# Transformer block with gated two-branch attention and squared-ReLU feed-forward layer

A Trainium2 kernel in raw Bass, and a series of changes to it. Each change is traced through the code, then its result is given.

The sync engine streams weight slabs through a ring of four `w_raw` buffers; the scalar engine copies each into a high part, the low part is formed by subtraction, and the tensor engine multiplies the high and low parts. Attention runs in 32 steps of two units each, over scores, maxima, exponentials, transposes and value products, while the gate products are issued in between. The feed-forward layer runs in eight chunks: up slabs give squared-ReLU rows, and seven block products of a Strassen-type scheme accumulate in PSUM banks 0 to 5. In the first seven chunks the vector engine adds each product into `common` or `sums`; in the last chunk it scales by `r2`, and the sync engine stores `sums`. The engines are ordered by counted semaphores such as `product_done`, `sum_read`, `t_ready`, `b_lo_ready` and `out_ready`; all but the last of these have thresholds computed from the chunk number.

## The inputs

The reference program's inputs, by name, type and shape:

~~~text
x: float32 [1, 512, 1024]
rel_bias: float32 [32, 16]
g_mix: float32 [1, 1024]
w_in: float32 [1, 1024, 4352]
b_gate: float32 [1, 2048]
q_norm_a: float32 [1, 64]
k_norm_a: float32 [1, 64]
q_norm_b: float32 [1, 64]
k_norm_b: float32 [1, 64]
sinks: float32 [1, 8]
w_branch_a: float32 [1, 512, 1024]
w_branch_b: float32 [1, 512, 1024]
w_out: float32 [1, 1024, 1024]
g_ffn: float32 [1, 1024]
w_ff1: float32 [1, 1024, 4096]
w_ff2: float32 [1, 4096, 1024]
~~~

## The kernel

This version passes the check below. Parts that the changes do not touch are left out, as marked.

~~~python
import numpy as np
import concourse.bass as bass
from concourse import mybir
from contextlib import ExitStack
D, S, HD, DFF = 1024, 512, 64, 4096
P = 128
KT = D // P
QT = S // P
NBUCKET, MAXDIST, WINDOW = 32, 2048, 128
EPS = 1e-6
MASK = -1e30
NH = 16
N_QKV, N_GATE, N_BRANCH, N_OUT = 18, 16, 8, 8
G_GATE = N_QKV
G_BRANCH = G_GATE + N_GATE
G_OUT = G_BRANCH + N_BRANCH
G_FF = G_OUT + N_OUT
CHUNKS, TILES = 8, 4
N_FF = CHUNKS * TILES
G_DOWN = G_FF + N_FF
N_SLABS = G_DOWN + N_FF
LATE = G_BRANCH + 2
AHEAD = 7
RAW, WS = 4, 2
FIRST = 2
WARM_UP = 10
QKV_KIND = ["k", "q", "q", "v", "q", "v", "q", "v"] + ["k", "q"] * 4 + ["v"] * 2
QKV_TILE = [0, 1, 2, 0, 3, 1, 4, 2] + [5, 9, 6, 10, 7, 11, 8, 12] + [3, 4]
FIRST_A = 8
Y_B, Y_A = 1, 9
C_MIX, C_FFN, C_BGATE, C_NORM, C_SINK, N_PAR = 0, 8, 16, 32, 36, 44
T_A, T_B, N_TAB = 0, 640, 1024
B11, B12, B21, B22 = range(4)
PRODUCTS = 7
X_BANK, Z_BANK, Y_BANK = 0, 2, 4
BANK_OF = [X_BANK, Z_BANK, Y_BANK, X_BANK, Z_BANK, Y_BANK, Z_BANK]
READ_LAST = [3, 6, 5, 0, 1, 2, 4]
OPENS = (0, 1, 2)
SUM_OF = [None, 1, 3, 0, 3, 1, 2]
SLOT = [0, 1, 2, 3, 0, 1, 2]
FREED_BY = [4, 5, 6, 3, 0, 1, 2]
U_ORDER = [0, 4, 1, 2, 3, 5, 6]
T_UNITS, B_UNITS = (1, 2, 4, 6), (0, 3, 5)
STEPS = 4 * NH // 2
def norm_column(slab):
    return C_NORM + (0 if slab < FIRST_A else 2) + (QKV_KIND[slab] == "q")
def build(nc, x_t, slabs, params, table, onehot, tab_dram, out):
    F32, R = mybir.dt.float32, mybir.dt.float32r
    ALU, ACT = mybir.AluOpType, mybir.ActivationFunctionType
    ctx = ExitStack()
    with ctx:
        def sb(name, shape, dt):
            return ctx.enter_context(nc.sbuf_tensor(name, shape, dt))
        def two(name, shape):
            at = nc.sbuf_base
            first = sb(name, shape, R)
            return first, nc.alloc_sbuf_tensor_at(name + "_again", shape, F32, offset=at)
        def sem(name):
            return ctx.enter_context(nc.semaphore(name))
# ... lines 60 to 79 left out
        bank = [ctx.enter_context(nc.psum_tensor(f"bank{i}", [P, 512], F32)) for i in range(8)]
        xsq = [store[:, j, :] for j in (8, 9, 10, 11)]
        x_sum = store[:, 12, :]
        r_inv_sq = store[:, 11, :]
        r_root, r_root_sq = store[:, 6, :], store[:, 10, :]
        sq, mean_sq = [store[:, j, :] for j in (14, 3)], [store[:, j, :] for j in (15, 0)]
        root, root_sq = [store[:, j, :] for j in (8, 1)], [store[:, j, :] for j in (7, 2)]
        fix = store[:, 9, :]
        pre = [store[:, 13, :], store[:, 5, :]]
        sq_hi, sq_lo = [pt_hi[:, j, :] for j in (0, 1)], [pt_lo[:, j, :] for j in (0, 2)]
        pre_v = store[:, 10, :]
        tab = bias_m[0:NH, 0:2, :].rearrange("p a n -> p (a n)")
        hot = probs[0:NBUCKET + 1, 0:2, :].rearrange("p a n -> p (a n)")
        tabw = probs[0:NBUCKET + 1, 2, 0:NH]
        tmp_a, tmp_b = probs[:, 0, :], probs[:, 1, :]
        def flat(block):
            return block.rearrange("p a n -> p (a n)")
        v_block = [v_parts[:, j, :, :, :].rearrange("p t a d -> p (t a d)") for j in range(5)]
        raw_b = [flat(bias_m[:, 0:2, :]), flat(bias_m[:, 2:4, :]),
                 flat(qk_hi_again[:, 8:10, :]), flat(qk_hi_again[:, 10:12, :])]
        t_1, t_2 = flat(qk_lo_again[:, 8:10, :]), flat(qk_lo_again[:, 10:12, :])
        unit_from = [raw_b[B11], t_2, t_1, raw_b[B21], raw_b[B12], raw_b[B22], t_2]
        unit_hi = v_block[0:4]
        unit_lo = [v_block[4], flat(pt_hi[:, 0:2, :]), flat(pt_hi[:, 2:4, :]), flat(pt_lo[:, 0:2, :])]
        u_raw = probs
        def u_block(row, part):
            return u_raw[:, row:row + 3:2, S // 2 * part:S // 2 * (part + 1)]
        def halves(tile):
            return tile.rearrange("p (a n) -> p a n", a=2)
        a11, a12, a21, a22 = u_block(0, 0), u_block(1, 0), u_block(0, 1), u_block(1, 1)
        s_2, s_3 = halves(x_lo_again[:, 7, :]), halves(x_hi_again[:, 7, :])
        s_4 = halves(y_both[:, :])
        u_from = [a11, s_2, a21, a12, s_3, s_4, a22]
        sums = [[store[:, 2 * j + m, :] for m in range(2)] for j in range(4)]
        common = [pt_lo_again[:, 2 + m, :] for m in range(2)]
        x1_rows = store[:, 8:16, :].rearrange("p (t a) n -> p t (a n)", a=2)
        ms2, r2 = softmax[:, 0, 0:QT], softmax[:, 1, 0:QT]
        arrived = [sem(f"slab_arrived{i}") for i in range(RAW)]
        x_arrived = [sem(f"x_arrived{i}") for i in range(KT)]
        par_arrived = sem("par_arrived")
        tab_arrived = sem("tab_arrived")
        tab_stored = sem("tab_stored")
        bias_arrived = [sem(f"bias_arrived{i}") for i in range(4)]
        out_stored = sem("out_stored")
        const_ready, ident_ready = sem("const_ready"), sem("ident_ready")
        par_ready = sem("par_ready")
        w_hi_ready, w_lo_ready = sem("w_hi_ready"), sem("w_lo_ready")
        slab_done = sem("slab_done")
        acc_read = sem("acc_read")
        x_hi_ready, x_lo_ready = sem("x_hi_ready"), sem("x_lo_ready")
        xsq_ready, xsum_ready = sem("xsq_ready"), sem("xsum_ready")
        first_arrived = [sem("first_arrived0"), sem("first_arrived1")]
        first_ready = sem("first_ready")
        rest_ready = sem("rest_ready")
        ms_done, ms_ready, r_root_ready, r_ready = (sem(n) for n in ("ms_done", "ms_ready", "r_root_ready", "r_ready"))
# ... lines 135 to 162 left out
        def qk_count(slab):
            return sum(kind != "v" for kind in QKV_KIND[:slab])
        def v_count(slab):
            return sum(kind == "v" for kind in QKV_KIND[:slab])
        def read(g):
            return g - N_QKV + 1
        def acc(g):
            return bank[(0, 1, 2, 6, 7)[g % 5]]
        def is_v(g):
            return QKV_KIND[g] == "v"
        N_QK, N_V = qk_count(N_QKV), v_count(N_QKV)
        def key_tiles(i, qt):
            return QT - 1 - qt, min(2, qt + 1) if i < 8 else qt + 1
        HEADS = [slice(0, HD), slice(HD, P)]
        def units(step):
            p, qt = step // QT, QT - 1 - step % QT
            return [(2 * step + e, 2 * p + e, e, qt) for e in range(2)]
        def slot(u):
            return (u % 4) ^ 2
        def reversed_tiles(i, qt):
            k0, nk = key_tiles(i, qt)
            return slice(P * k0, P * (k0 + nk))
        def scores_at(i, e, qt):
            at = S // 2 if (qt % 2 == 0 if i < 8 else qt == 0) else 0
            return bank[3 + e][:, at:at + P * key_tiles(i, qt)[1]]
        def score_steps(step):
            if STEPS // 2 <= step and step % QT < 2:
                return (step,)
            return (step, step + 1) if step % 2 == 0 else ()
        def q_tile(i):
            return (1 + i // 2) if i < 8 else (Y_A + i // 2 - 4)
        def k_tile(i):
            return 0 if i < 8 else 5 + i // 2 - 4
        def y_tile(p):
            return (Y_B + p) if p < 4 else (Y_A + p - 4)
        def branch_banks(n):
            return (bank[3], bank[1]) if n % 2 else (bank[0], bank[4])
        def y_bank(e):
            return bank[2] if e else bank[7]
        def y_part(i):
            return store[0:HD, 14 + i % 2, :] if i < NH - 4 else bias_m[0:HD, i % 2, :]
        def unit_count(k, c):
            return c * PRODUCTS + (k + 1)
        def u_count(k, c):
            return c * PRODUCTS + (U_ORDER.index(k) + 1)
        def product_count(k, m, c):
            return c * (2 * PRODUCTS) + (2 * PRODUCTS + 2 * k + m + 1)
        def freed_count(k, c):
            return product_count(FREED_BY[k], 1, c) - (2 * PRODUCTS if FREED_BY[k] >= k else 0)
        def sum_at(k, m):
            return common[m] if k == 0 else sums[SUM_OF[k]][m]
        def tokens(j, m):
            return m + 2 * (j // 2)
        def x1_part(j, m):
            return store[:, 8 + 2 * tokens(j, m) + j % 2, :]
        def load_first(engine, g):
            engine.dma_start(w_raw[:, g, 0:FIRST * P], slabs[g][:, 0:FIRST * P]).then_inc(first_arrived[g], 16)
        def load_rest(engine, g):
            engine.dma_start(w_raw[:, g, FIRST * P:D], slabs[g][:, FIRST * P:D]).then_inc(arrived[g], 16)
        block = ctx.enter_context(nc.Block())
        @block.sync
        def _(sp):
            def load_slab(g):
                if g >= RAW:
                    if g < RAW + 2:
                        sp.wait_ge(first_ready, g - RAW + 1)
                        sp.wait_ge(rest_ready, g - RAW + 1)
                    else:
                        sp.wait_ge(w_lo_ready, g - RAW)
                sp.dma_start(w_raw[:, g % RAW, :], slabs[g]).then_inc(arrived[g % RAW], 16)
            def load_bias(i):
                if i >= 4:
                    sp.wait_ge(max_ready, 8 * (i // 2 - 1))
                else:
                    sp.wait_ge(tab_stored, 16)
                at, n = (T_B, 2 * P) if i < 8 else (T_A, S)
                src = bass.AP(tensor=tab_dram.tensor, offset=i * N_TAB + at, ap=[[1, P], [1, n]])
                sp.dma_start(bias_m[:, i % 4, 0:n], src).then_inc(bias_arrived[i % 4], 16)
            sp.dma_start(par[:, :], params).then_inc(par_arrived, 16)
            for k in range(KT):
                sp.dma_start(store[:, k, :], x_t[k]).then_inc(x_arrived[k], 16)
            load_first(sp, 1)
            load_rest(sp, 1)
            sp.dma_start(hot, onehot).then_inc(tab_arrived, 16)
            sp.dma_start(tabw[0:NBUCKET, :], table).then_inc(tab_arrived, 16)
            def load_down(b, src):
                sp.dma_start(raw_b[b], src).then_inc(b_arrived[b], 16)
            def slab_of(c, g):
                if isinstance(c, int):
                    return slabs[c * TILES + g]
                at = sp.snap(c * TILES + g)
                return slabs[bass.ds(at, 1)].rearrange("a p n -> (a p) n")
            for g in range(2, G_FF + AHEAD):
                if g == 16:
                    sp.wait_ge(tab_copied, 2)
                    sp.dma_start(tab_dram, tab).then_inc(tab_stored, 16)
                if g == 17:
                    for i in range(4):
                        load_bias(i)
                if g >= G_GATE + 7 and (g - G_GATE - 3) % 2 == 0 and g - G_GATE - 3 < NH:
                    load_bias(g - G_GATE - 3)
                    load_bias(g - G_GATE - 2)
                if G_BRANCH + 6 <= g < G_OUT + 6:
                    n = g - G_BRANCH - 6
                    sp.wait_ge(acc_read, read(G_BRANCH + n))
                    sp.dma_start(store[:, n, :], x_t[n]).then_inc(x2_arrived[n], 16)
                if G_OUT + 5 <= g < G_OUT + 9:
                    if g == G_OUT + 5:
                        sp.wait_ge(max_ready, 2 * STEPS)
                        sp.wait_ge(slab_done, G_OUT)
                    b = (B11, B12, B22, B21)[g - G_OUT - 5]
                    load_down(b, slabs[G_DOWN + b])
                load_slab(g)
            def load_up(j, c):
                src = slab_of(c, G_FF + j)
                sp.wait_ge(w_lo_ready, c * TILES + (G_FF + j - RAW))
                sp.dma_start(w_raw[:, (G_FF + j) % RAW, :], src).then_inc(arrived[(G_FF + j) % RAW], 16)
            def reload(b, k, c):
                src = slab_of(c, G_DOWN + TILES + b)
                sp.wait_ge(product_done, product_count(k, 1, c))
                load_down(b, src)
            def loads(c, ups):
                for j in ups:
                    load_up(j, c)
                reload(B11, 2, c)
                reload(B12, 4, c)
                reload(B22, 5, c)
                reload(B21, 5, c)
            with sp.Fori(0, CHUNKS - 2) as c:
                loads(c, range(AHEAD, AHEAD + TILES))
            loads(CHUNKS - 2, [AHEAD])
            for n, (j, m) in enumerate((j, m) for j in (0, 3, 1, 2) for m in range(2)):
                sp.wait_ge(out_ready, n + 1)
                sp.dma_start(out[tokens(j, m)][:, S * (j % 2):S * (j % 2 + 1)], sums[j][m]).then_inc(out_stored, 16)
            sp.wait_ge(out_stored, 16 * 8)
        @block.gpsimd
        def _(pool):
            pool.memset(ident[:, :], 0.0).then_inc(ident_ready, 1)
            pool.wait_ge(ident_ready, 1)
            pool.affine_select(out=ident[:, :], in_=ident[:, :], compare_op=ALU.not_equal, fill=1.0,
                               base=0, pattern=[[-1, P]], channel_multiplier=1).then_inc(ident_ready, 1)
            def split_lo(g, count, lots=1):
                pool.wait_ge(w_hi_ready, count)
                pool.tensor_tensor(w_lo[:, g % WS, :], w_raw[:, g % RAW, :],
                                   w_hi[:, g % WS, :].bitcast(F32), ALU.subtract).then_inc(w_lo_ready, lots)
            def qk_split_lo(g):
                t, n = QKV_TILE[g], qk_count(g)
                pool.wait_ge(qk_hi_ready, n + 1)
                pool.tensor_tensor(qk_lo[:, t, :], pre[n % 2], qk_hi[:, t, :].bitcast(F32),
                                   ALU.subtract).then_inc(qk_lo_ready, 1)
# ... lines 313 to 318 left out
            def y_lo(p):
                pool.wait_ge(y_hi_ready, p + 1)
                pool.tensor_tensor(qk_lo[:, y_tile(p), :], y_both[:, :], qk_hi[:, y_tile(p), :].bitcast(F32),
                                   ALU.subtract).then_inc(y_lo_ready, 1)
# ... lines 323 to 339 left out
            def zero(n):
                pool.wait_ge(x1t_done, n + 1)
                pool.wait_ge(x1_lo_ready, n + 1)
                pool.memset(store[:, n, :], 0.0).then_inc(zero_ready, 1)
            for n in range(LATE + 2 + N_OUT, G_FF + 3):
                split_lo(n, n + 3)
# ... lines 346 to 348 left out
            def up_lo(j, c):
                split_lo(G_FF + j, c * TILES + (G_FF + j + 3))
            def down_lo(k, c):
                pool.wait_ge(unit_hi_ready, unit_count(k, c))
                pool.tensor_tensor(unit_lo[SLOT[k]], unit_from[k], unit_hi[SLOT[k]].bitcast(F32),
                                   ALU.subtract).then_inc(b_lo_ready, 1)
            def chunk_lows(c, last=False):
                down_lo(0, c)
                up_lo(3, c)
# ... lines 358 to 365 left out
        def _(act):
            def split_hi(g, c=0):
                act.wait_ge(arrived[g % RAW], 16 * (g // RAW + 1) + c * (16 * TILES // RAW))
                if g >= WS:
                    act.wait_ge(slab_done, c * TILES + (g - WS + 1))
                act.activation(w_hi[:, g % WS, :], w_raw[:, g % RAW, :], ACT.Copy).then_inc(w_hi_ready, 1)
            def hi_part(g, part, loaded):
                act.wait_ge(loaded, 16)
                act.activation(w_hi[:, g, part], w_raw[:, g, part], ACT.Copy).then_inc(w_hi_ready, 1)
# ... lines 375 to 388 left out
            for k in range(KT):
                if k == 3:
                    split_hi(2)
                if k > 4:
                    act.wait_ge(xsum_ready, k - 4)
                act.activation(xsq[k % 4] if k else x_sum, store[:, k, :], ACT.Square).then_inc(xsq_ready, 1)
            def qkv_square(g):
                n = qk_count(g)
# ... lines 397 to 407 left out
            def qkv_hi(g):
                n, t = qk_count(g), QKV_TILE[g]
                act.wait_ge(pre_ready, n + 1)
                act.activation(qk_hi[:, t, :], pre[n % 2], ACT.Copy).then_inc(qk_hi_ready, 1)
            def v_hi(g):
                act.wait_ge(vt_done, v_count(g) + 1)
                act.activation(v_parts[:, QKV_TILE[g], :, 0::2, :],
                               bank[5][:, :].rearrange("p (t e d) -> p t e d", t=QT, e=2),
                               ACT.Copy).then_inc(v_hi_ready, 1)
# ... lines 417 to 457 left out
            def probs_t_hi(step):
                for u, i, e, qt in units(step):
                    keys = reversed_tiles(i, qt)
                    act.wait_ge(pt_done, u + 1)
                    act.activation(pt_hi[:, slot(u), keys], bank[5 + e][:, keys], ACT.Copy).then_inc(pt_hi_ready, 1)
            def gate(n):
                for j in (n, 8 + n):
                    act.wait_ge(acc_read, read(G_GATE + j))
                    act.activation(store[:, j, :], store[:, j, :], ACT.Sigmoid,
                                   bias=par[:, C_BGATE + j:C_BGATE + j + 1]).then_inc(gate_ready, 1)
# ... lines 468 to 473 left out
            def y_hi(p):
                act.wait_ge(y_sum_ready, 2 * p + 2)
                act.activation(qk_hi[:, y_tile(p), :], y_both[:, :], ACT.Copy).then_inc(y_hi_ready, 1)
# ... lines 477 to 501 left out
            def x1_rows_copy(n):
                act.wait_ge(x1t_done, n + 1)
                act.activation(x1_rows[:, :, P * n:P * n + P], bank[n % 5][:, :].rearrange("p (t n) -> p t n", t=QT),
                               ACT.Copy).then_inc(x1_rows_ready, 1)
            for n in range(N_OUT):
                act.wait_ge(acc_read, read(G_OUT + n))
# ... lines 508 to 512 left out
            def relu(j, c):
                act.wait_ge(slab_done, c * TILES + (G_FF + j + 1))
                act.activation(u_raw[:, j % TILES, :], bank[7 - j % 2][:, :], ACT.Relu).then_inc(relu_ready, 1)
            def square(j, c):
                act.wait_ge(relu_ready, c * TILES + (j + 1))
                u = u_raw[:, j % TILES, :]
                act.activation(u, u, ACT.Square).then_inc(u_ready, 1)
            def down_hi(k, c):
                if k in T_UNITS:
                    act.wait_ge(t_ready, c * 4 + {1: 2, 2: 1, 4: 3, 6: 4}[k])
                else:
                    act.wait_ge(b_arrived[{0: B11, 3: B21, 5: B22}[k]], c * 16 + 16)
                act.wait_ge(product_done, freed_count(k, c))
                act.activation(unit_hi[SLOT[k]], unit_from[k], ACT.Copy).then_inc(unit_hi_ready, 1)
            def u_part_hi(k, c):
                if k in (1, 2, 4, 5):
                    act.wait_ge(s_ready, c * 4 + {4: 1, 2: 2, 1: 3, 5: 4}[k])
                else:
                    act.wait_ge(u_ready, c * TILES + (3 if k == 0 else 4))
                act.activation(halves(x_hi[:, k, :]), u_from[k], ACT.Copy).then_inc(u_hi_ready, 1)
            def chunk(c, last=False):
                down_hi(0, c)
                down_hi(1, c)
# ... lines 536 to 545 left out
                u_part_hi(4, c)
                relu(3, c)
                square(3, c)
                for k in U_ORDER[2:]:
                    u_part_hi(k, c)
                if not last:
                    split_hi(G_FF + 5, c)
                    split_hi(G_FF + 6, c)
                down_hi(4, c)
                if not last:
                    act.wait_ge(u_lo_ready, c * PRODUCTS + PRODUCTS)
                    relu(4, c)
                    square(4, c)
                down_hi(5, c)
                down_hi(6, c)
            relu(0, 0)
            split_hi(G_FF + 2)
            square(0, 0)
            x1_rows_copy(KT - 1)
            act.wait_ge(x1_rows_ready, KT)
            for t in range(QT):
                if t:
                    act.wait_ge(ms2_ready, t)
                act.activation(flat(u_raw[:, 2:4, :]), x1_rows[:, t, :], ACT.Square,
                               accum_out=ms2[:, t:t + 1]).then_inc(ms2_ready, 1)
            with act.Fori(0, CHUNKS - 1) as c:
                chunk(c)
            chunk(CHUNKS - 1, True)
        @block.vector
        def _(dve):
            dve.memset(ones[:, :], 1.0 / D).then_inc(const_ready, 1)
            for a in range(2):
                for b in range(2):
                    last = dve.memset(head_ones[HD * a:HD * (a + 1), HD * b:HD * (b + 1)].bitcast(F32),
                                      1.0 / HD if a == b else 0.0)
            last.then_inc(const_ready, 1)
            dve.memset(tabw[NBUCKET:NBUCKET + 1, :], MASK).then_inc(const_ready, 1)
            dve.wait_ge(par_arrived, 16)
            for a in (1, 3):
                col = par[:, C_NORM + a:C_NORM + a + 1]
                dve.tensor_scalar(col, col, HD ** -0.5, None, ALU.mult).then_inc(par_ready, 1)
            sinks = par[:, C_SINK:C_SINK + 8]
            dve.tensor_scalar(sinks, sinks, -1.0, None, ALU.mult).then_inc(par_ready, 1)
            def split_first(g):
                part = slice(0, FIRST * P)
                dve.wait_ge(w_hi_ready, 2 * g + 1)
                dve.tensor_tensor(w_lo[:, g, part], w_raw[:, g, part], w_hi[:, g, part].bitcast(F32),
                                  ALU.subtract).then_inc(first_ready, 1)
            def split_rest(g):
                part = slice(FIRST * P, D)
                dve.wait_ge(w_hi_ready, 2 * g + 2)
                dve.tensor_tensor(w_lo[:, g, part], w_raw[:, g, part], w_hi[:, g, part].bitcast(F32),
                                  ALU.subtract).then_inc(rest_ready, 1)
            for k in range(KT):
# ... lines 600 to 603 left out
                dve.wait_ge(x_hi_ready, k + 1)
                dve.scalar_tensor_tensor(out=x_lo[:, k, :], in0=store[:, k, :],
                                         scalar=par[:, C_MIX + k:C_MIX + k + 1],
                                         in1=x_hi[:, k, :].bitcast(F32), op0=ALU.mult,
# ... lines 608 to 628 left out
            def x_mean_square():
                dve.wait_ge(ms_done, 1)
                dve.tensor_scalar(r_inv_sq, bank[5][:, :], EPS, None, ALU.add).then_inc(ms_ready, 1)
                dve.wait_ge(ms_ready, 1)
# ... lines 633 to 667 left out
            def table_half(h):
                dve.wait_ge(tab_done, h + 1)
                dve.tensor_copy(tab[:, S * h:S * h + S], bank[5][0:NH, :]).then_inc(tab_copied, 1)
# ... lines 671 to 705 left out
            def reciprocals(step):
                dve.wait_ge(exp_ready, 2 * step + 2)
                c = 2 * step % 8
                dve.reciprocal(rec[:, c:c + 2], den[:, c:c + 2]).then_inc(rec_ready, 1)
            def probs_t_lo(u, i, e, qt):
                keys = reversed_tiles(i, qt)
                dve.wait_ge(pt_hi_ready, u + 1)
                dve.tensor_tensor(pt_lo[:, slot(u), keys], bank[5 + e][:, keys], pt_hi[:, slot(u), keys].bitcast(F32),
                                  ALU.subtract).then_inc(pt_lo_ready, 1)
            def gate_scale(j):
                dve.wait_ge(slab_done, G_GATE + j + 1)
                dve.tensor_tensor(store[:, j, :], bank[j % 2][:, :], r_all[:, :],
                                  ALU.mult).then_inc(acc_read, 1)
# ... lines 719 to 725 left out
            def y_lo(p):
                dve.wait_ge(y_hi_ready, p + 1)
                dve.tensor_tensor(qk_lo[:, y_tile(p), :], y_both[:, :], qk_hi[:, y_tile(p), :].bitcast(F32),
                                  ALU.subtract).then_inc(y_lo_ready, 1)
# ... lines 730 to 778 left out
            def weight_sums(c):
                dve.wait_ge(b_arrived[B11], c * 16 + 16)
                dve.wait_ge(b_arrived[B12], c * 16 + 16)
                dve.tensor_tensor(t_1, raw_b[B12], raw_b[B11], ALU.subtract).then_inc(t_ready, 1)
                dve.wait_ge(b_arrived[B22], c * 16 + 16)
                dve.wait_ge(t_ready, c * 4 + 1)
                dve.tensor_tensor(t_2, raw_b[B22], t_1, ALU.subtract).then_inc(t_ready, 1)
                down_lo(1, c)
                down_lo(2, c)
                dve.tensor_tensor(raw_b[B12], raw_b[B22], raw_b[B12], ALU.subtract).then_inc(t_ready, 1)
                dve.wait_ge(b_arrived[B21], c * 16 + 16)
                dve.tensor_tensor(t_2, raw_b[B21], t_2, ALU.subtract).then_inc(t_ready, 1)
            def down_lo(k, c):
                dve.wait_ge(unit_hi_ready, unit_count(k, c))
                dve.tensor_tensor(unit_lo[SLOT[k]], unit_from[k], unit_hi[SLOT[k]].bitcast(F32),
                                  ALU.subtract).then_inc(t_lo_ready, 1)
            def u_part_lo(k, c):
                dve.wait_ge(u_hi_ready, u_count(k, c))
                dve.tensor_tensor(halves(x_lo[:, k, :]), u_from[k], halves(x_hi[:, k, :]).bitcast(F32),
                                  ALU.subtract).then_inc(u_lo_ready, 1)
            def u_sums(c):
                dve.wait_ge(u_ready, c * TILES + 3)
                dve.tensor_tensor(s_3, a11, a21, ALU.subtract).then_inc(s_ready, 1)
                u_part_lo(0, c)
                u_part_lo(4, c)
                dve.wait_ge(u_ready, c * TILES + 4)
                dve.tensor_tensor(a21, a21, a22, ALU.add).then_inc(s_ready, 1)
                dve.wait_ge(s_ready, c * 4 + 2)
# ... lines 807 to 811 left out
            def add_product(k, m, c):
                dve.wait_ge(product_done, product_count(k, m, c))
                if k == 4:
                    dve.wait_ge(sum_read, product_count(2, m, c))
                to = sum_at(k, m)
                dve.tensor_tensor(to, bank[BANK_OF[k] + m][:, :], to, ALU.add).then_inc(sum_read, 1)
            def add_products(c):
                for k in range(PRODUCTS):
                    for m in range(2):
# ... lines 821 to 823 left out
                        if (k, m) == (3, 0):
                            down_lo(6, c)
            dve.wait_ge(x1_rows_ready, KT)
            dve.wait_ge(zero_ready, KT)
            dve.memset(flat(pt_lo_again[:, 2:4, :]), 0.0).then_inc(sum_read, 2 * PRODUCTS)
            dve.wait_ge(ms2_ready, QT)
            dve.tensor_scalar(r2, ms2, 1.0 / D, EPS, ALU.mult, ALU.add).then_inc(r2_ready, 1)
            dve.wait_ge(r2_ready, 1)
# ... lines 832 to 837 left out
            weight_sums(c)
            dve.wait_ge(sum_read, product_count(0, -1, c))
            dve.wait_ge(r2_ready, 2)
            for j in range(4):
# ... lines 842 to 846 left out
            def scaled_product(k, m, ready):
                t = tokens(SUM_OF[k], m)
                to = sum_at(k, m)
                dve.wait_ge(product_done, product_count(k, m, c))
                dve.scalar_tensor_tensor(out=to, in0=bank[BANK_OF[k] + m][:, :], scalar=r2[:, t:t + 1], in1=to,
                                         op0=ALU.mult, op1=ALU.add).then_inc(ready, 1)
            def scaled_common(j):
                for m in range(2):
                    t = tokens(j, m)
                    dve.scalar_tensor_tensor(out=sums[j][m], in0=common[m], scalar=r2[:, t:t + 1], in1=sums[j][m],
                                             op0=ALU.mult, op1=ALU.add).then_inc(rest_sum_ready, 1)
# ... lines 858 to 864 left out
            scaled_product(2, 1, sum_read)
            dve.wait_ge(sum_read, product_count(2, 1, c))
            scaled_common(3)
            scaled_product(3, 0, out_ready)
# ... lines 869 to 882 left out
        def _(pe):
# ... lines 884 to 891 left out
            def weight(g, kt):
                c = slice(P * kt, P * kt + P)
                return w_hi[:, g % WS, c], w_lo[:, g % WS, c]
            def slab_part(g, acc, moving, kts, start=True, stop=True):
                return products(acc[:, :], [weight(g, kt) + moving(kt) for kt in kts], start, stop)
            def from_x(kt):
                return x_hi[:, kt, :], x_lo[:, kt, :]
            def from_qk(kt):
                return qk_hi[:, kt, :], qk_lo[:, kt, :]
            def head_norm_sum(g):
# ... lines 902 to 906 left out
                pe.matmul(o, head_ones, sq_hi[n % 2], start=True, stop=False)
                pe.matmul(o, head_ones, sq_lo[n % 2], start=False, stop=True).then_inc(ss_done, 1)
            def v_transpose(g):
                pe.wait_ge(pre_v_ready, v_count(g) + 1)
# ... lines 911 to 917 left out
            def after(g):
                if is_v(g):
                    v_transpose(g)
                else:
                    head_norm_sum(g)
# ... lines 923 to 927 left out
            def table_product(h):
                if h:
                    pe.wait_ge(tab_copied, 1)
                else:
                    pe.wait_ge(tab_arrived, 32)
                    pe.wait_ge(const_ready, 3)
                    pe.wait_ge(v_lo_ready, v_count(8))
                pe.matmul(bank[5][0:NH, :], tabw, hot[:, S * h:S * h + S], start=True, stop=True).then_inc(tab_done, 1)
            def mean_square(total, out_):
                return pe.matmul(out_[:, :], ones[:, :].to_broadcast([P, P]), total, start=True, stop=True)
# ... lines 938 to 942 left out
            AFTER = {(3, 0): 0, (3, 2): 1, (3, 7): 2, (5, 3): 3}
            AFTER.update({(g, KT - 1): g - 1 for g in range(5, N_QKV)})
            def low_x(kt, stop):
                pe.wait_ge(x_lo_ready, kt + 1)
                return pe.matmul(acc(0)[:, :], weight(0, kt)[0], x_lo[:, kt, :], start=False, stop=stop)
            for kt in range(KT):
# ... lines 949 to 957 left out
                if kt:
                    low_x(kt - 1, False)
            low_x(KT - 1, True).then_inc(slab_done, 1)
            for g in range(N_QKV):
                if g > 1:
# ... lines 963 to 983 left out
                last.then_inc(slab_done, 1)
            def scores(step):
                steps = score_steps(step)
                if step and steps:
                    pe.wait_ge(max_ready, 2 * step)
                for of in steps:
                    for a in range(3):
                        for u, i, e, qt in units(of):
                            k0, nk = key_tiles(i, qt)
                            q = (qk_lo if a == 1 else qk_hi)[HEADS[e], q_tile(i), P * qt:P * qt + P]
                            k = (qk_lo if a == 2 else qk_hi)[HEADS[e], k_tile(i), P * k0:P * (k0 + nk)]
                            last = pe.matmul(scores_at(i, e, qt), q, k, start=(a == 0), stop=(a == 2))
                            if a == 2:
                                last.then_inc(scores_done, 1)
            def probs_transpose(step):
                for u, i, e, qt in units(step):
                    pe.wait_ge(probs_ready, u + 1)
                    if u >= 2:
                        pe.wait_ge(pt_lo_ready, u - 1)
                    k0, nk = key_tiles(i, qt)
                    for j in range(nk):
                        r = P * (k0 + j)
                        last = pe.transpose(bank[5 + e][:, r:r + P], probs[:, u % 4, P * j:P * j + P], ident[:, :])
                    last.then_inc(pt_done, 1)
            def values(step):
                for (u, i, e, high), (_, _, _, low) in zip(units(step - 1), units(step)):
# ... lines 1010 to 1017 left out
                    for r, qt, count in work:
# ... lines 1019 to 1022 left out
                        pe.matmul(y_bank(e)[:, qs], both, pt_hi[:, slots, keys],
                                  start=(count == 2 and r == shared[0]), stop=False, skip_group_check=True)
                        last = pe.matmul(y_bank(e)[0:HD, qs], v_parts[:, v, r, 2 * e, :], pt_lo[:, slots, keys],
                                         start=False, stop=((r, qt, count) == work[-1]), skip_group_check=True)
                    if low == 0:
                        last.then_inc(pv_done, 1)
            def gate_part(j, kts, stop):
                g = G_GATE + j
                if kts[0] == 0:
                    pe.wait_ge(w_lo_ready, g)
                    if j < 2:
                        qkv_read(g - 3)
                    else:
                        pe.wait_ge(acc_read, read(g - 2))
                last = slab_part(g, bank[j % 2], from_x, kts, kts[0] == 0, stop)
                if stop:
                    last.then_inc(slab_done, 1)
            pe.wait_ge(qk_lo_ready, qk_count(FIRST_A))
            pe.wait_ge(ss_read, N_QK)
            for step in range(STEPS):
                if step == 2:
                    pe.wait_ge(pre_ready, N_QK)
                    pe.wait_ge(pre_v_ready, N_V)
                    pe.wait_ge(v_lo_ready, N_V)
                if step == STEPS // 2:
                    pe.wait_ge(qk_lo_ready, N_QK)
                if step >= 2:
                    probs_transpose(step - 2)
                scores(step)
                kts = [0, 1, 2, 3] if step % 2 == 0 else [4, 5, 6, 7]
                gate_part(step // 2, kts, step % 2 == 1)
                if step == 0:
                    after(N_QKV - 1)
                if step >= 3 and step % 2:
                    values(step - 2)
            def branch_b(n, kts=(0, 1, 2, 3)):
                g = G_BRANCH + n
                if kts[0] == 0:
                    pe.wait_ge(w_lo_ready, g)
                    if n == 0:
                        pe.wait_ge(acc_read, read(g - 2))
                    elif n == 1:
                        pe.wait_ge(max_ready, 2 * STEPS)
                    else:
                        pe.wait_ge(acc_read, read(g - 2))
                slab_part(g, branch_banks(n)[0], lambda kt: from_qk(Y_B + kt), kts, kts[0] == 0, kts[-1] == 3)
            def branch_a(n, kts):
                last = slab_part(G_BRANCH + n, branch_banks(n)[1], lambda kt: from_qk(Y_A + kt - 4), kts,
                                 kts[0] == 4, kts[-1] == 7)
                if kts[-1] == 7:
                    last.then_inc(slab_done, 1)
# ... lines 1074 to 1101 left out
            def x1_transpose(n):
                pe.wait_ge(acc_read, read(G_OUT + n))
                if n >= 5:
                    pe.wait_ge(x1_rows_ready, n - 4)
                for t in range(QT):
                    last = pe.transpose(bank[n % 5][:, P * t:P * t + P], store[:, n, P * t:P * t + P], ident[:, :])
                    if (n, t) == (N_OUT - 2, 0):
                        last.then_inc(product_done, 2 * PRODUCTS)
                last.then_inc(x1t_done, 1)
            out_part(0, range(KT - 1))
            out_part(1, [0, 1])
            out_part(0, [KT - 1])
            out_part(1, range(2, KT))
            x1_transpose(0)
            for n in range(2, N_OUT):
                out_part(n, range(KT))
                x1_transpose(n - 1)
            def up(j, c):
                g = G_FF + j
                pe.wait_ge(w_lo_ready, c * TILES + g)
                if j >= 2:
                    pe.wait_ge(relu_ready, c * TILES + (j - 1))
                slab_part(g, bank[7 - j % 2], from_qk, range(KT)).then_inc(slab_done, 1)
            def product(k, c, final=False):
                if k in T_UNITS:
                    pe.wait_ge(t_lo_ready, c * 4 + (T_UNITS.index(k) + 1))
                else:
                    pe.wait_ge(b_lo_ready, c * 3 + (B_UNITS.index(k) + 1))
                pe.wait_ge(u_lo_ready, u_count(k, c))
                high, low = (halves(of[SLOT[k]]) for of in (unit_hi, unit_lo))
                for m in range(2):
                    back = READ_LAST[k]
                    if final and k == 6:
                        pe.wait_ge(out_ready, 3 + m)
                    else:
                        pe.wait_ge(sum_read, product_count(back, m, c) - (2 * PRODUCTS if back >= k else 0))
                    out_ = bank[BANK_OF[k] + m][:, :]
                    for p in range(2):
                        at = slice(S // 2 * p + P * m, S // 2 * p + P * m + P)
                        u_high, u_low = x_hi[:, k, at], x_lo[:, k, at]
                        pe.matmul(out_, u_high, high[:, p, :], start=(k in OPENS and p == 0), stop=False,
                                  skip_group_check=True)
                        pe.matmul(out_, u_high, low[:, p, :], start=False, stop=False, skip_group_check=True)
                        last = pe.matmul(out_, u_low, high[:, p, :], start=False, stop=(p == 1),
                                         skip_group_check=True)
                    last.then_inc(product_done, 1)
            pe.wait_ge(w_lo_ready, G_FF)
            for kt in range(KT):
                pe.wait_ge(x1_lo_ready, kt + 1)
                last = slab_part(G_FF, bank[7], from_qk, [kt], kt == 0, kt == KT - 1)
            last.then_inc(slab_done, 1)
            x1_transpose(N_OUT - 1)
            with pe.Fori(0, CHUNKS - 1) as c:
                for j in range(1, TILES + 1):
                    up(j, c)
                for k in range(PRODUCTS):
                    product(k, c)
            for j in range(1, TILES):
                up(j, CHUNKS - 1)
            for k in range(PRODUCTS):
                product(k, CHUNKS - 1, True)
def rel_bucket(n):
    n = np.maximum(n, 0)
    exact = NBUCKET // 2
    nf = np.maximum(n, 1).astype(np.float32)
    large = exact + (np.log(nf / np.float32(exact)) / np.float32(np.log(MAXDIST / exact))
                     * np.float32(NBUCKET - exact)).astype(np.int32)
    return np.where(n < exact, n, np.minimum(large, NBUCKET - 1))
def distance_onehot():
    hot = np.zeros((NBUCKET + 1, N_TAB), np.float32)
    for at, n, limit in ((T_A, T_B, S), (T_B, N_TAB - T_B, WINDOW)):
        d = np.arange(n) - (P - 1)
        row = np.where((d >= 0) & (d < limit), rel_bucket(d), NBUCKET)
        hot[row, at + np.arange(n)] = 1.0
    return hot
def as_slabs(w):
    n = w.shape[1] // P
    return w.reshape(KT, P, n, P).transpose(2, 1, 0, 3).reshape(n, P, D)
def kernel(**inputs):
    import concourse.bacc as bacc
    from concourse.bass_utils import run_bass_kernel_spmd
    a = {k: np.asarray(v) for k, v in inputs.items()}
# ... lines 1184 to 1196 left out
    half = D // 2
    down = a["w_ff2"][0].reshape(CHUNKS, 2, 2, P, 2, half).transpose(0, 2, 4, 3, 1, 5).reshape(N_FF, P, D)
    slabs = np.concatenate([as_slabs(w_qkv), as_slabs(w_branch), as_slabs(a["w_out"][0]),
                            as_slabs(a["w_ff1"][0]), down])
    def columns(v):
        return v.reshape(-1, P).T
    def twice(v):
        return np.tile(v.reshape(-1, 1), (2, 1))
    params = np.concatenate(
        [columns(a["g_mix"]), columns(a["g_ffn"]), columns(a["b_gate"]), twice(a["k_norm_b"]),
         twice(a["q_norm_b"]), twice(a["k_norm_a"]), twice(a["q_norm_a"]),
         np.tile(a["sinks"].reshape(1, 8)[:, order_b], (P, 1))], axis=1)
# ... lines 1209 to 1216 left out
    aps = [nc.dram_tensor(k, v.shape, F32, kind="ExternalInput").ap() for k, v in arrays.items()]
    tab_dram = nc.dram_tensor("tab_dram", (NH, N_TAB), F32, kind="Internal").ap()
    out = nc.dram_tensor("out", (QT, P, D), F32, kind="ExternalOutput").ap()
# ... lines 1220 to 1223 left out
~~~

## The check

Each version is built for the chip and then run in the instruction-level simulator with its race detector on. The run must end, and the outputs must be finite and agree with the reference within bounds. A version can fail by a data race (a PSUM bank conflict among them), a semaphore race, a deadlock, NaN or inf, wrong values, a read of memory that it has not written, or a refusal by the build. The simulator fills memory that was never written with NaN and refuses most reads of bytes that still belong to an earlier tile.

## Change 1, to the kernel above

~~~diff
--- before.py
+++ after.py
@@ -277,17 +277,22 @@
                 src = slab_of(c, G_FF + j)
                 sp.wait_ge(w_lo_ready, c * TILES + (G_FF + j - RAW))
                 sp.dma_start(w_raw[:, (G_FF + j) % RAW, :], src).then_inc(arrived[(G_FF + j) % RAW], 16)
-            def reload(b, k, c):
-                src = slab_of(c, G_DOWN + TILES + b)
-                sp.wait_ge(product_done, product_count(k, 1, c))
-                load_down(b, src)
             def loads(c, ups):
-                for j in ups:
+                b11, b12, b21, b22 = (slab_of(c, G_DOWN + TILES + b) for b in (B11, B12, B21, B22))
+                sp.wait_ge(b_lo_ready, c * 3 + 1)
+                sp.wait_ge(t_ready, c * 4 + 1)
+                load_down(B11, b11)
+                for j in ups[0:1]:
                     load_up(j, c)
-                reload(B11, 2, c)
-                reload(B12, 4, c)
-                reload(B22, 5, c)
-                reload(B21, 5, c)
+                sp.wait_ge(b_lo_ready, c * 3 + 2)
+                sp.wait_ge(t_ready, c * 4 + 4)
+                load_down(B21, b21)
+                for j in ups[1:]:
+                    load_up(j, c)
+                sp.wait_ge(t_lo_ready, c * 4 + 3)
+                load_down(B12, b12)
+                sp.wait_ge(b_lo_ready, c * 3 + 3)
+                load_down(B22, b22)
             with sp.Fori(0, CHUNKS - 2) as c:
                 loads(c, range(AHEAD, AHEAD + TILES))
             loads(CHUNKS - 2, [AHEAD])
~~~

The change replaces `reload` and its `product_done` waits with waits on `b_lo_ready`, `t_ready` and `t_lo_ready`, and interleaves the `load_down` and `load_up` calls. Two things are to be checked: whether each `load_down` is issued only after every read and write of its `raw_b` block in that chunk, and whether no engine needs a later `load_up` slab before it can satisfy the waits ahead of that load.

`raw_b[B11]` is read by `down_hi(0)`, `down_lo(0)` and the `t_1` subtraction. `b_lo_ready` 3c+1 ends the low split, which itself waited for the high copy, and `t_ready` 4c+1 ends the subtraction. B21 is read by unit 3's two splits and the fourth sum: `b_lo_ready` 3c+2 and `t_ready` 4c+4. B12 is rewritten by the third sum and then split as unit 4, third in `T_UNITS`: `t_lo_ready` 4c+3. B22 feeds the second and third sums and unit 5: the earlier `t_ready` wait and `b_lo_ready` 3c+3. Of the weights, products read only `unit_hi` and `unit_lo`, so each reload follows its block's last use.

`load_up` in `loads(c, ...)` brings feed-forward slabs 4c+7 to 4c+10. The scalar engine's splits for chunk c end with `split_hi(G_FF + 6, c)`, slab 4c+6, and the tensor engine's `up` reaches 4c+4. Those slabs were preloaded or came from `loads(c - 1, ...)`, as did the blocks behind `b_arrived` c*16+16.

Every wait in `loads(c, ...)` thus names chunk c work that needs none of its loads. With `[AHEAD]`, `ups[1:]` is simply empty.

Verdict: it passes the check.

Result: the version passed the check.

## Change 2, to the kernel above

~~~diff
--- before.py
+++ after.py
@@ -1159,7 +1159,7 @@
             for j in range(1, TILES):
                 up(j, CHUNKS - 1)
             for k in range(PRODUCTS):
-                product(k, CHUNKS - 1, True)
+                product(k, CHUNKS - 1)
 def rel_bucket(n):
     n = np.maximum(n, 0)
     exact = NBUCKET // 2
~~~

The change drops the `True` argument from the last chunk's `product` calls, so product 6 there waits on `sum_read` instead of `out_ready`. Two things are to be checked: whether the wait taken orders product 6's first matmul into `Z_BANK + m` after the vector engine's read of product 4, and whether `sum_read` reaches `product_count(READ_LAST[6], m, CHUNKS - 1)` in the last chunk.

Products 1, 4 and 6 all use `Z_BANK`, and `READ_LAST[6]` is 4. The wait in chunk 7 becomes `sum_read` >= `product_count(4, m, 7)` = 98 + 14 + 8 + m + 1 = 121 + m. In the numbering of one count per drain, that is the read of product 4, so passing it would order the matmul after that read.

`sum_read` starts with 14 from the memset and gains 14 in each of seven chunks: 112. Products 0 to 2 of the last chunk take it to 118, the value of the printed `dve.wait_ge(sum_read, product_count(2, 1, c))`. From `scaled_product(3, 0, out_ready)` the drains of products 3 to 6 are the eight `out_ready` counts that the sync engine awaits for sums 0, 3, 1 and 2. `scaled_product` raises one semaphore only, so product 4 raises `out_ready` to 3 and 4 and leaves `sum_read` at 118.

The tensor engine stops ahead of product 6 with `product_done` at 124. The vector engine's drain of product 6 needs 125, and the sync engine needs `out_ready` 7, which that drain raises. The circle is closed.

Verdict: it deadlocks.

Result: the version deadlocked.

~~~text
DeadlockException: Deadlock detected!
simulate(): machine quiescent with 31 timeline(s) still parked — deadlock:
  core 0 I-2857: parked on SemWait { wait: SyncWait { sync_type: semaphore, id: 201, ant_name: Some("product_done"), wait_mode: sem_ge_imm, wait_value: Some(125), wait_reg: None }, receive_overhead_ns: 7 }
  core 0 I-2859: parked on DeviceAcquire { device: Engine { engine: DVE, component: WAIT_STAGE }, role: OTHER, parts: DeviceParts { mask: 65535, mode: 0 } }
  core 0 I-348: parked on SemWait { wait: SyncWait { sync_type: semaphore, id: 204, ant_name: Some("out_ready"), wait_mode: sem_ge_imm, wait_value: Some(7), wait_reg: None }, receive_overhead_ns: 0 }
  core 0 I-5554: parked on DeviceAcquire { device: Engine { engine: PE, component: WAIT_STAGE }, role: OTHER, parts: DeviceParts { mask: 65535, mode: 0 } }
[cut]
~~~

## Change 3, to the kernel above

~~~diff
--- before.py
+++ after.py
@@ -564,8 +564,6 @@
             x1_rows_copy(KT - 1)
             act.wait_ge(x1_rows_ready, KT)
             for t in range(QT):
-                if t:
-                    act.wait_ge(ms2_ready, t)
                 act.activation(flat(u_raw[:, 2:4, :]), x1_rows[:, t, :], ACT.Square,
                                accum_out=ms2[:, t:t + 1]).then_inc(ms2_ready, 1)
             with act.Fori(0, CHUNKS - 1) as c:
@@ -1122,7 +1120,7 @@
                 if j >= 2:
                     pe.wait_ge(relu_ready, c * TILES + (j - 1))
                 slab_part(g, bank[7 - j % 2], from_qk, range(KT)).then_inc(slab_done, 1)
-            def product(k, c, final=False):
+            def product(k, c):
                 if k in T_UNITS:
                     pe.wait_ge(t_lo_ready, c * 4 + (T_UNITS.index(k) + 1))
                 else:
@@ -1131,10 +1129,7 @@
                 high, low = (halves(of[SLOT[k]]) for of in (unit_hi, unit_lo))
                 for m in range(2):
                     back = READ_LAST[k]
-                    if final and k == 6:
-                        pe.wait_ge(out_ready, 3 + m)
-                    else:
-                        pe.wait_ge(sum_read, product_count(back, m, c) - (2 * PRODUCTS if back >= k else 0))
+                    pe.wait_ge(sum_read, product_count(back, m, c) - (2 * PRODUCTS if back >= k else 0))
                     out_ = bank[BANK_OF[k] + m][:, :]
                     for p in range(2):
                         at = slice(S // 2 * p + P * m, S // 2 * p + P * m + P)
@@ -1159,7 +1154,7 @@
             for j in range(1, TILES):
                 up(j, CHUNKS - 1)
             for k in range(PRODUCTS):
-                product(k, CHUNKS - 1, True)
+                product(k, CHUNKS - 1)
 def rel_bucket(n):
     n = np.maximum(n, 0)
     exact = NBUCKET // 2
~~~

The change removes the `ms2_ready` wait between the four `ACT.Square` activations and removes `final` from `product`, leaving the `sum_read` wait for every chunk. Two things are to be checked: whether successive activations may write `u_raw[:, 2:4, :]` and their `ms2` columns with no wait between them, and whether `sum_read` reaches the count product 6 waits for in the last chunk.

All four activations write `flat(u_raw[:, 2:4, :])`, the same 1024 elements per partition of `probs`; of their outputs only the `ms2` columns differ. The wait left directly ahead of them is `act.wait_ge(x1_rows_ready, KT)`, which concerns the copies into `x1_rows`. Each activation raises `ms2_ready`, but the next no longer waits for it. The Trainium skill's page on ScalarE activation LUTs states that back-to-back ACTIVATEs overlap by about 93 ns, so queue order does not end one write before the next. The write at t = 1 is therefore unordered against the write at t = 0: a data race on `probs`.

On a chip these squares are scratch: `square` reads such a row only after `relu` has rewritten it. The rule broken is the race detector's.

There is a second fault. In chunk 7 product 6 waits for `sum_read` 121, while products 0 to 2 leave it at 112 + 6 = 118 and `scaled_product(3, 0, out_ready)` turns to another semaphore. That would block, but the squares stand ahead of `act.Fori`, and chunk 7 needs that loop to finish, so the race is met first.

Verdict: it fails with a data race.

Result: the version failed with a data race.

~~~text
RaceCondition: Single-core race (core 0)
WRITE(probs) without proper synchronization with prior op WRITE(probs) which is Activation instruction #386, but this WRITE is only synchronized with Activation instructions through #385.
Prior Instruction I-1570 : ACT Activation wait:S[x1_rows_ready]>=8 out=[dt.float32@probs_set+1024:[[2048, 128], [1, 1024]], dt.float32@softmax_set:[[24, 128], [1, 1]]] in=[dt.float32@store_set+4096:[[8192, 128], [1, 1024]], 0, 1, 0] func=ActivationFunctionType.Square  update:S[ms2_ready]++1
Current Instruction I-1571 : ACT Activation out=[dt.float32@probs_set+1024:[[2048, 128], [1, 1024]], dt.float32@softmax_set+1:[[24, 128], [1, 1]]] in=[dt.float32@store_set+5120:[[8192, 128], [1, 1024]], 0, 1, 0] func=ActivationFunctionType.Square  update:S[ms2_ready]++1
~~~
